# A change to a kernel

A Trainium2 kernel in Tile. Each change is traced through the code before it is run; then its result is given, and at the end why.

## The inputs

From the reference program:

~~~python
D_MODEL = 1024
BATCH = 1
SEQ = 512
DEPTH = 2
CTX_LEN = 256
GRID_W = 64
HEAD_DIM = 64
ATTN_HEADS = 8
ATTN_KV_HEADS = 2
ATTN_GROUP = ATTN_HEADS // ATTN_KV_HEADS
WINDOW = 128
ATTN_BLOCK = 128
RET_HEADS = 8
RET_DK = 64
RET_DV = 64
RET_CHUNK = 128
FOURIER_GROUPS = 4
FOURIER_DIM = 128
ATTN_WIDTH = ATTN_HEADS * HEAD_DIM
KV_WIDTH = ATTN_KV_HEADS * HEAD_DIM
RET_QK_WIDTH = RET_HEADS * RET_DK
RET_WIDTH = RET_HEADS * RET_DV
FOURIER_WIDTH = FOURIER_GROUPS * FOURIER_DIM
N_BRANCH = 3
IN_WIDTHS = (ATTN_WIDTH, KV_WIDTH, KV_WIDTH, RET_QK_WIDTH, RET_QK_WIDTH, RET_WIDTH, RET_WIDTH, FOURIER_WIDTH, N_BRANCH * D_MODEL)
IN_COLS = sum(IN_WIDTHS)
N_GROUPS = 4
EXPERTS_PER_GROUP = 8
N_EXPERTS = N_GROUPS * EXPERTS_PER_GROUP
TOP_K = 2
EXPERT_HIDDEN = 512
MOE_BLOCK = 128
ROPE_BASE = 10000.0
NORM_EPS = 1e-6
GN_EPS = 1e-5
kernel_name = "hybrid_flow_backbone"
F32 = jnp.float32
_drawn_inputs = setup_inputs
def setup_inputs(seed: int = 0) -> dict:
    key = jax.random.key(seed)
    ks = jax.random.split(key, 24)
    D = D_MODEL
    nrm = lambda k, shape, s: jax.random.normal(k, shape, F32) * s
    base_logit = jnp.asarray(np.log(2.0 ** (5 + np.arange(RET_HEADS)) - 1.0).astype(np.float32))
    return {
        'x': nrm(ks[0], (BATCH, SEQ, D), 1.0),
        'c': nrm(ks[1], (BATCH, D), 1.0),
        'ctx': nrm(ks[2], (BATCH, CTX_LEN, D), 1.0),
        'c_ctx': nrm(ks[3], (D,), 1.0),
        'norm_mix': 1.0 + nrm(ks[4], (DEPTH, D), 0.05),
        'norm_ffn': 1.0 + nrm(ks[5], (DEPTH, D), 0.05),
        'w_ada': nrm(ks[6], (DEPTH, D, 6 * D), 0.5 * D ** -0.5),
        'b_ada': nrm(ks[7], (DEPTH, 6 * D), 0.02),
        'w_in': nrm(ks[8], (DEPTH, D, IN_COLS), D ** -0.5),
        'attn_sink': nrm(ks[9], (DEPTH, ATTN_HEADS), 0.5),
        'ret_decay_fwd': base_logit[None, :] + nrm(ks[10], (DEPTH, RET_HEADS), 0.1),
        'ret_decay_bwd': base_logit[None, :] + nrm(ks[11], (DEPTH, RET_HEADS), 0.1),
        'w_branch_attn': nrm(ks[12], (DEPTH, ATTN_WIDTH, D), ATTN_WIDTH ** -0.5),
        'w_branch_fourier': nrm(ks[13], (DEPTH, FOURIER_WIDTH, D), FOURIER_WIDTH ** -0.5),
        'w_branch_ret': nrm(ks[14], (DEPTH, RET_WIDTH, D), RET_WIDTH ** -0.5),
        'w_out': nrm(ks[15], (DEPTH, D, D), D ** -0.5),
        'w_router_group': nrm(ks[16], (DEPTH, D, N_GROUPS), D ** -0.5),
        'b_router_group': nrm(ks[17], (DEPTH, N_GROUPS), 0.01),
        'w_router_expert': nrm(ks[18], (DEPTH, D, N_EXPERTS), D ** -0.5),
        'b_router_expert': nrm(ks[19], (DEPTH, N_EXPERTS), 0.01),
        'w_exp_gate': nrm(ks[20], (DEPTH, N_EXPERTS, D, EXPERT_HIDDEN), D ** -0.5),
        'w_exp_up': nrm(ks[21], (DEPTH, N_EXPERTS, D, EXPERT_HIDDEN), D ** -0.5),
        'w_exp_down': nrm(ks[22], (DEPTH, N_EXPERTS, EXPERT_HIDDEN, D), EXPERT_HIDDEN ** -0.5),
        'norm_final': 1.0 + nrm(ks[23], (D,), 0.05),
    }
def setup_inputs(seed=0):
    import zlib
    import numpy as np
    out = dict(_drawn_inputs(seed))
    spreads = {}
    factors = {'attn_sink': 25.303, 'b_router_group': 35.15, 'b_router_expert': 6.661}
    for name, (base, spread) in spreads.items():
        noise = np.random.default_rng([zlib.crc32(name.encode()), seed]).standard_normal(out[name].shape)
        drawn = base * np.exp(spread * noise) if base else spread * noise
        out[name] = __import__('jax').numpy.asarray(drawn.astype(out[name].dtype))
    for name, factor in factors.items():
        out[name] = (out[name] * factor).astype(out[name].dtype)
    return out
~~~

## The kernel

This version passes the check below. Parts that the changes do not touch are left out, as marked.

~~~python
import math
from contextlib import ExitStack
import numpy as np
import concourse.bass as bass
import concourse.tile as tile
from concourse import mybir
from concourse._compat import with_exitstack
F32 = mybir.dt.float32
R32 = mybir.dt.float32r
I32 = mybir.dt.int32
U32 = mybir.dt.uint32
AF = mybir.ActivationFunctionType
OP = mybir.AluOpType
AX = mybir.AxisListType
ET = mybir.EngineType
PSUM = bass.MemoryType.PSUM
DRAM = bass.MemoryType.DRAM
D = 1024
NT = 6
SYNC = mybir.DependencyInfo(mybir.DependencyClass.Sync, mybir.DependencyReason.DATA)
T = 768
NE = 32
NEG = -1.0e30
BIG = 4194304.0
NSL = (1, 2)
SLOTS = ([1] * 31 + [2], [1] * 31 + [2])
T1_CA, T1_SA, T1_CR, T1_SR = 0, 512, 1024, 1536
T1_KA, T1_VA, T1_CEN = 0, 768, 1536
M_5, M_2, M_MID = 0, 128, 640
T2_LAT, T2_CTX, T2_CF, T2_ALT, T2_ALTC, T2_ROW, T2_ROWC, T2_N = 0, 1024, 1280, 1536, 1540, 1542, 1799, 1928
CP, _o = {}, 0
for _k, _n in (("ident", 128), ("tri", 128), ("iota1", 64), ("iota0", 32), ("i64", 16), ("kcon", 96), ("tok2", 6),
               ("hbm2", 2), ("zc", 2), ("bo", 2)):
    CP[_k] = (_o, _o + _n)
    _o += _n
T3_E1, T3_E2, T3_XF, T3_XB = 0, 128, 256, 384
def bcast_rows(ap_row, n, p=128):
    return bass.AP(tensor=ap_row.tensor, offset=ap_row.offset, ap=[[0, p], [1, n]])
def bmid(ap, n):
    return ap.unsqueeze(1).broadcast_to([ap.shape[0], n, ap.shape[1]])
def blast(ap, n):
    k = len(ap.shape)
    return ap.unsqueeze(k).broadcast_to(list(ap.shape) + [n])
@with_exitstack
def tile_backbone(ctx: ExitStack, tc: tile.TileContext, a: dict, out: bass.AP, stop=None, dbg=None):
    nc = tc.nc
    PE, ACT, DVE, POOL, SP = nc.tensor, nc.scalar, nc.vector, nc.gpsimd, nc.sync
    big = ctx.enter_context(tc.tile_pool(name="big", bufs=20))
    raws = ctx.enter_context(tc.tile_pool(name="raws", bufs=4))
    hls = ctx.enter_context(tc.tile_pool(name="hls", bufs=3))
    w2 = ctx.enter_context(tc.tile_pool(name="w2", bufs=7))
    cst = ctx.enter_context(tc.tile_pool(name="cst", bufs=1))
    sm = ctx.enter_context(tc.tile_pool(name="sm", bufs=2))
    psmm = ctx.enter_context(tc.tile_pool(name="psmm", bufs=3, space=PSUM))
    pssc = ctx.enter_context(tc.tile_pool(name="pssc", bufs=2, space=PSUM))
    pstr = ctx.enter_context(tc.tile_pool(name="pstr", bufs=2, space=PSUM))
    psov = ctx.enter_context(tc.tile_pool(name="psov", bufs=1, space=PSUM))
    drp = ctx.enter_context(tc.tile_pool(name="drp", bufs=1, space=DRAM))
    cnt = [0]
    def nm(s):
        cnt[0] += 1
        return f"{s}_{cnt[0]}"
    def unit(name, dtype=F32, n=2048):
        return big.tile([128, n], dtype, name=nm(name), tag="c8")
    def W2(name, n=512, dtype=F32):
        return w2.tile([128, n], dtype, name=nm(name), tag="w2")
    def ps(pool, tag):
        return pool.tile([128, 512], F32, name=nm(tag), tag=tag)
    def psm():
        return ps(psmm, "mm")
    def pss():
        return ps(pssc, "sc")
    def pst():
        return ps(pstr, "tr")
    def pso():
        return ps(psov, "ov")
    def small(n, name, dtype=F32, bufs=2):
        return sm.tile([128, n], dtype, name=nm(name), tag=name, bufs=bufs)
    def const(n, name, src=None, dtype=F32):
        t = cst.tile([128, n], dtype, name=name)
        if src is not None:
            SP.dma_start(t, src)
        return t
    mod_d = drp.tile([2, 2, 6144], F32, name="mod_d")
    h2_d = [drp.tile([2 * n, 512], F32, name=f"h2_d{n}") for n in (768, 512)]
    y_d = [drp.tile([4 * n, 512], F32, name=f"y_d{n}") for n in (768, 512)]
    x_d = drp.tile([512, 1024], F32, name="x_d")
# ... lines 88 to 93 left out
    for i, src in enumerate((a["x"][0:256, :], a["x"][256:512, :], a["ctx"])):
        ACT.dma_start(xin[i].rearrange("p (t c) -> p t c", t=2), src.rearrange("(t p) c -> p t c", p=128))
    ident, tri, iota1, iota0, i64 = (cp[:, CP[k][0]:CP[k][1]] for k in ("ident", "tri", "iota1", "iota0", "i64"))
    tok2, hbm2, zc, bo = (cp[:, CP[k][0]:CP[k][1]] for k in ("tok2", "hbm2", "zc", "bo"))
    kcon = cp[:, CP["kcon"][0]:CP["kcon"][1]].rearrange("p (k e) -> p k e", k=3)
    cs = cst.tile([128, 8 * 32], F32, name="cs", tag="V_")
# ... lines 100 to 102 left out
    ACT.activation(cs3[:, :, 0:2], cin.rearrange("p (k m) -> p k m", k=8), AF.Silu)
    ones = const(128, "ones")
    DVE.memset(ones, 1.0)
    mhalf = const(16, "mhalf")
    DVE.memset(mhalf, -0.5)
    def rsqrt(dst, src, n):
        POOL.tensor_tensor(dst, src, mhalf[:, 0:n], op=OP.pow)
    def ada_part(l, q, kc, acc, start, stop):
        w = unit("wada")
        SP.dma_start(w, a["w_ada"][l, q, kc])
        for c in range(4):
            PE.matmul(acc[c * 32:c * 32 + 32, :], cs3[:, kc, :], w[:, c * 512:c * 512 + 512],
                      start=start, stop=stop, skip_group_check=True)
    def ada_finish(l, q, row):
        if q != 1:
# ... lines 118 to 130 left out
    def ada_feature(l, row):
        a1 = const(16, f"a1_{l}")
        b1 = const(16, f"b1_{l}")
        t = pst()
        for s in range(4):
            PE.transpose(t[:, s * 128:s * 128 + 128], row[:, s * 128:s * 128 + 128], ident)
        tv = t.rearrange("p (s w h m) -> p s w h m", s=4, w=2, h=2)
        for st in range(2):
            for w, dst in ((0, b1), (1, a1)):
                dv = dst[:, st * 8:st * 8 + 8].rearrange("p (h s) -> p h s", h=2)
                DVE.tensor_copy(dv, tv[:, :, w, :, st].transpose([0, 2, 1]))
        ab[l] = (a1, b1)
    def ada_now(l, q):
        acc = pso()
        for kc in range(8):
            ada_part(l, q, kc, acc, kc == 0, kc == 7)
        row = cst.tile([128, 512], F32, name=nm("arow"), tag="arow")
        SP.dma_start(row, a["b_ada"][l, q])
        DVE.tensor_tensor(row, acc, row, op=OP.add)
        ada_finish(l, q, row)
    def ada_steps():
        for l, q in ((0, 1), (0, 2), (1, 0), (1, 1)):
            row = cst.tile([128, 512], F32, name=nm("arow"), tag="arow")
            SP.dma_start(row, a["b_ada"][l, q])
            for kc in range(8):
                acc = pso()
                ada_part(l, q, kc, acc, True, True)
                DVE.tensor_tensor(row, acc, row, op=OP.add)
                if kc == 7:
                    ada_finish(l, q, row)
                yield
        row = cst.tile([128, 512], F32, name=nm("arow"), tag="arow")
        SP.dma_start(row, a["b_ada"][1, 2])
        total = unit("total")
        for kc in range(8):
# ... lines 166 to 172 left out
            if kc == 7:
                acc = pso()
                for c in range(4):
                    PE.matmul(acc[c * 32:c * 32 + 32, :], cs[:, 21:53], total[:, c * 512:c * 512 + 512],
                              start=True, stop=True, skip_group_check=True)
                DVE.tensor_tensor(row, acc, row, op=OP.add)
                ada_finish(1, 2, row)
            yield
    ada_it = ada_steps()
    def ada_step():
        next(ada_it, None)
    def mod_bcast(dst, l, st, which):
        SP.dma_start(dst, bcast_rows(mod_d[l, st:st + 1, which * 1024:which * 1024 + 1024], 1024))
    def split_load(src):
        r = raws.tile([128, 512], F32, name=nm("raw"), tag="raw")
        SP.dma_start(r, src)
        hl = hls.tile([128, 2, 512], R32, name=nm("hl"), tag="hl")
        ACT.copy(hl[:, 0], r)
        DVE.tensor_tensor(hl[:, 1], r, hl[:, 0].bitcast(F32), op=OP.subtract)
        return hl
    def split_to(dh, dl, src):
        ACT.copy(dh, src)
        DVE.tensor_tensor(dl, src, dh.bitcast(F32), op=OP.subtract)
# ... lines 196 to 214 left out
    def proj(l, ft, segs):
        w = [split_load(a["w_in"][l, ft, hh]).rearrange("p w (k c) -> p w k c", k=4) for hh in range(2)]
        res = [psm() for _ in segs]
        for hh in range(2):
            for o, (h, lo, n) in list(zip(res, segs))[::-1 if l == 0 else 1]:
                for k in range(4):
                    kc = hh * 4 + k
                    wh, wl = w[hh][:, 0, k, :], w[hh][:, 1, k, :]
                    PE.matmul(o[:, 0:n], wh, h[kc], start=kc == 0, stop=False)
                    PE.matmul(o[:, 0:n], wh, lo[kc], start=False, stop=False)
                    PE.matmul(o[:, 0:n], wl, h[kc], start=False, stop=kc == 7)
        if l == 0:
            ada_step()
# ... lines 228 to 230 left out
        def load(j):
            i, hh = halves[j]
            return split_load(a["w_in"][l, todo[i][0], hh]).rearrange("p w (k c) -> p w k c", k=4)
# ... lines 234 to 253 left out
    SWAP = [(i + 16) % 32 for i in range(32)]
    def rot(dst, p, cos, sin):
        s = W2("shuf")
        DVE.tensor_tensor(dst, p, cos, op=OP.mult)
        DVE.stream_shuffle(s, p, SWAP)
        POOL.tensor_tensor(s, s, sin, op=OP.mult)
        POOL.tensor_tensor(dst, dst, s, op=OP.add)
    def to_tokens(dst, src, segs, by=None):
        for lo, n in segs:
            t = pst()
            for i in range(n):
                if by is None:
                    PE.transpose(t[:, i * 128:i * 128 + 128], src(lo + i), ident)
                else:
                    PE.matmul(t[:, i * 128:i * 128 + 128], src(lo + i), by, start=True, stop=True)
            ACT.copy(dst[:, lo:lo + n, :], t[:, 0:n * 128].rearrange("p (i c) -> p i c", i=n))
# ... lines 270 to 273 left out
        DVE.tensor_tensor(e, e, x, op=OP.max)
        ACT.activation(e, e, AF.Exp, scale=-1.0)
        DVE.tensor_scalar(z, e, 2.0, None, op0=OP.add)
        DVE.reciprocal(z, z)
        DVE.tensor_tensor(z, z, e, op=OP.mult)
        DVE.tensor_tensor(z2, z, z, op=OP.mult)
# ... lines 280 to 283 left out
        DVE.tensor_tensor(p, p, z, op=OP.mult)
        DVE.tensor_scalar(z, x, 0.0, None, op0=OP.min)
        DVE.scalar_tensor_tensor(dst, p, -2.0, z, op0=OP.mult, op1=OP.add)
    decay = {}
    def decay_logs(l):
        dec = small(16, "dec", bufs=1)
        SP.dma_start(dec, bcast_rows(a["dec"][l:l + 1], 16))
        lg = cst.tile([128, 16], F32, name=f"lg{l}", tag="lg")
# ... lines 292 to 297 left out
        lgp = cst.tile([128, 8], F32, name=f"lgp{l}", tag="lgp")
        log_sigmoid(lgp, decp, 8)
        g128 = cst.tile([128, 8], F32, name=f"g128{l}", tag="g128")
        ACT.activation(g128, lgp, AF.Exp, scale=128.0)
        Z = cst.tile([128, 16], F32, name=f"Z{l}", tag="Z")
# ... lines 303 to 305 left out
        DVE.tensor_scalar(Z, Z, 0.125, None, op0=OP.mult)
        sink = cst.tile([128, 8], F32, name=f"sink{l}", tag="sink")
        SP.dma_start(sink, bcast_rows(a["sink"][l:l + 1], 8))
        nsink = cst.tile([128, 8], F32, name=f"nsink{l}", tag="nsink")
        DVE.tensor_scalar(nsink, sink, -1.0, None, op0=OP.mult)
        return lg, lgp, g128, Z, sink, nsink
    def decay_tables(lg, lgp):
# ... lines 313 to 317 left out
        XI = misc[:, 1024:2048].rearrange("p (g d i) -> p g d i", g=4, d=2)
# ... lines 319 to 328 left out
    def layer(l, xt_l, xt_c):
        full = l == 0
        NS = NSL[l]
        TL = [0, 1, 2, 3, 4, 5] if full else [2, 3, 4, 5]
        TN = len(TL) * 128
# ... lines 334 to 340 left out
        CA, SA = rope[:, T1_CA:T1_CA + 512], rope[:, T1_SA:T1_SA + 512]
        CR, SR = rope[:, T1_CR:T1_CR + 512], rope[:, T1_SR:T1_SR + 512]
# ... lines 343 to 350 left out
        def o_tiles(b):
            oT[b] = [unit("oh" + b, R32), unit("ol" + b, R32)]
            if full:
                octx[b] = unit("oc" + b, R32)
        def o_ap(b, w, g, ctx_):
            if ctx_:
                return octx[b][:, (w * 4 + g) * 256:(w * 4 + g) * 256 + 256]
            return oT[b][w][:, g * 512:g * 512 + 512]
# ... lines 359 to 385 left out
        def ret_chain(p, st):
# ... lines 387 to 389 left out
            SD = rb[:, 0:1536].rearrange("p (h t i) -> p h t i", h=2, t=6)
# ... lines 391 to 397 left out
            def inner(lo, n):
                sc = [pss(), pss()]
                for i in range(n):
                    ts = slice((lo + i) * 128, (lo + i) * 128 + 128)
                    for h in range(2):
                        hs = slice(h * 64, h * 64 + 64)
                        PE.matmul(sc[h][:, i * 128:i * 128 + 128], k[hs, ts], q[hs, ts], start=True, stop=True)
                for h in range(2):
                    DVE.tensor_tensor(SD[:, h, lo:lo + n, :], sc[h][:, 0:n * 128].rearrange("p (t i) -> p t i", t=n),
                                      bmid(Dt[:, p * 2 + h, :], n), op=OP.mult)
# ... lines 408 to 480 left out
        def q_ap(g):
            return sa[g % 2][:, 1280:2048]
        def att_q(g, r):
            q = q_ap(g)
            rot(q[:, lsl], r[-1], CA, SA)
            if full:
                ACT.copy(q[:, csl], r[0])
        def att(k, g, qt):
            q = q_ap(g)
            S = sa[k % len(sa)][:, 0:1280].rearrange("p (h n) -> p h n", h=2)
            PT = pa[k % 2][:, 0:1280].rearrange("p (u q) -> p u q", q=128)
# ... lines 492 to 496 left out
            W = nk * 128
# ... lines 498 to 574 left out
        def fou_take(fu, r):
            for o, seg in zip(r, ([csl, lsl] if full else [lsl])):
                ACT.copy(fu[:, seg], o)
        def fou(g, fu, t2):
            fb = unit("fb")
            CF = t2[:, T2_CF:T2_CF + 256]
            def seg(u, N, o0, o1, tc_, talt, trow, c_):
                M = N // 2
                nt = M // 128
                fold = fb[:, o0:o0 + N].rearrange("p (w n) -> p w n", w=2)
                AB = fb[:, o1:o1 + N].rearrange("p (t w c) -> p t w c", t=nt, w=2)
# ... lines 586 to 590 left out
                for i in range(nt):
                    for w in range(2):
                        PE.matmul(o1_[:, (i * 2 + w) * 128:(i * 2 + w) * 128 + 128], fold[:, w, i * 128:i * 128 + 128],
                                  CF[:, w * 128:w * 128 + 128], start=True, stop=True)
                ACT.copy(fb[:, o1:o1 + N], o1_[:, 0:N])
                e, o = pss(), pss()
                PE.matmul(e[:, M + 4:M + 6], CF[:, 0:128], u[:, M:M + 2], start=True, stop=True)
                a_ = small(1, "ss")
                DVE.tensor_copy(a_, e[:, M + 4:M + 5])
                for i in range(nt):
                    PE.matmul(e[:, 0:M], AB[:, i, 0, :], tab[:, i, 0, :], start=i == 0, stop=i == nt - 1,
                              skip_group_check=True)
                for i in range(nt):
                    PE.matmul(e[:, M:M + 2], AB[:, i, 0, :], t2[:, talt + i * 2:talt + i * 2 + 2],
                              start=i == 0, stop=i == nt - 1, skip_group_check=True)
                for i in range(nt):
                    PE.matmul(o[:, 0:M], AB[:, i, 1, :], tab[:, i, 1, :], start=i == 0, stop=i == nt - 1)
# ... lines 608 to 614 left out
                split_to(o_ap("F", 0, g, c_), o_ap("F", 1, g, c_), f)
            seg(fu[:, lsl], 512, 0, 768, T2_LAT, T2_ALT, T2_ROW, False)
            if full:
                seg(fu[:, csl], 256, 512, 1280, T2_CTX, T2_ALTC, T2_ROWC, True)
        def kv():
            pc, pl = proj(l, 16, both)
# ... lines 621 to 657 left out
        tiles = [(18 + g, qsegs, lambda r, g=g: att_q(g, r)) for g in (2, 3)]
        tiles += [(22 + g, qsegs, lambda r, g=g: fou_take(fus[g], r)) for g in (0, 1)]
        with tc.manual_schedule(engines={ET.PE}):
            attention(proj_pieces(l, tiles), 4 * len(tiles))
        o_tiles("F")
        t2 = unit("t2")
        SP.dma_start(t2[:, 0:T2_N], a["t2"])
        def gates(bi, d):
            res = []
            for o in proj(l, 26 + d * 3 + bi, qsegs):
                sg = W2("sg", o.shape[1])
                ACT.activation(sg, o, AF.Sigmoid)
                res.append(sg)
            return res
# ... lines 672 to 690 left out
        for bi, b in enumerate("RAF"):
# ... lines 692 to 697 left out
            for d in range(8):
                gp = ahead.pop(0) if ahead else gates(bi, d)
                w = split_load(a["w_br"][l, bi, d]).rearrange("p w (k c) -> p w k c", k=4)
                srcs = ([(True, 256, yc), (False, 512, yl)] if full else [(False, 512, yl)])
                for sg, (cx_, n, yacc) in zip(gp, srcs):
                    p = psm()
                    for k in range(4):
                        PE.matmul(p[:, 0:n], w[:, 0, k, :], o_ap(b, 0, k, cx_), start=k == 0, stop=False)
                        PE.matmul(p[:, 0:n], w[:, 0, k, :], o_ap(b, 1, k, cx_), start=False, stop=False)
                        PE.matmul(p[:, 0:n], w[:, 1, k, :], o_ap(b, 0, k, cx_), start=False, stop=k == 3)
                    y = yacc[d]
                    if bi == 0:
# ... lines 710 to 734 left out
        wr = cst.tile([128, 8, 40], F32, name=f"wr{l}", tag="wr")
        SP.dma_start(wr, a["w_r"][l])
        br = cst.tile([128, 40], F32, name=f"br{l}", tag="br")
        SP.dma_start(br, bcast_rows(a["b_r"][l:l + 1], 40))
        POH = cst.tile([128, 3, NT, NE], F32, name=f"POH_{l}", tag="arow")
        P1, OH1, OH2 = (POH[:, i] for i in range(3))
        Vs = cst.tile([128, NT, NS, 3], F32, name=f"Vs_{l}", tag="Vs_")
        pw = cst.tile([128, 4, NT], F32, name=f"pw_{l}", tag="pw_")
        Ms = cst.tile([128, NE], F32, name=f"Ms_{l}", tag="Ms_")
        DVE.memset(Ms, 0.0)
        def norm2(t):
            st = 1 if t < 2 else 0
            x = xt[t]
            hb = unit("hb")
            h2, hT = hb[:, 0:1024], hb[:, 1024:2048]
            s2, ss = small(2, "s2"), small(1, "ss")
            ACT.activation(hT[:, 0:768], x[:, 0:768], AF.Square, accum_out=s2[:, 0:1])
            yield
# ... lines 753 to 756 left out
            for hf, E in ((0, DVE), (1, POOL)):
                cs_ = slice(hf * 512, hf * 512 + 512)
                DVE.scalar_tensor_tensor(h2[:, cs_], x[:, cs_], ss, m2[0][st][:, cs_], op0=OP.mult, op1=OP.mult)
                E.tensor_tensor(h2[:, cs_], h2[:, cs_], m2[1][st][:, cs_], op=OP.add)
            r0 = (t - TL[0]) * 256
            POOL.dma_start(h2_d[l][r0:r0 + 256, :].rearrange("(p h) c -> p (h c)", h=2), h2)
            yield
            for hf in range(2):
# ... lines 765 to 767 left out
                ACT.copy(hT[:, hf * 512:hf * 512 + 512], tp)
            rp = pso()
            for k in range(8):
                PE.matmul(rp[:, 0:40], hT[:, k * 128:k * 128 + 128], wr[:, k, :], start=k == 0, stop=k == 7)
            lgt = small(40, "lgt")
            DVE.tensor_tensor(lgt, rp[:, 0:40], br, op=OP.add)
            g8, gi, gf = small(8, "g8"), small(8, "gi", U32), small(1, "gf")
            DVE.max(g8, lgt[:, 0:8])
            DVE.max_index(gi, g8, lgt[:, 0:8])
            DVE.tensor_copy(gf, gi[:, 0:1])
            ng, se, e4 = small(1, "ng"), small(1, "se"), small(4, "e4")
            DVE.tensor_scalar(ng, g8[:, 0:1], -1.0, None, op0=OP.mult)
            ACT.activation(e4, lgt[:, 0:4], AF.Exp, bias=ng, accum_out=se)
            pen = small(4, "pen")
            DVE.tensor_scalar(pen, iota0[:, 0:4], gf, -1.0, op0=OP.is_equal, op1=OP.add)
            DVE.tensor_scalar(pen, pen, -NEG, None, op0=OP.mult)
            lm = small(32, "lm")
            DVE.tensor_tensor(lm.rearrange("p (g e) -> p g e", g=4), lgt[:, 8:40].rearrange("p (g e) -> p g e", g=4),
                              blast(pen, 8), op=OP.add)
            m8, mi, mf = small(8, "m8"), small(8, "mi", U32), small(2, "mf")
            DVE.max(m8, lm)
            DVE.max_index(mi, m8, lm)
            DVE.tensor_copy(mf, mi[:, 0:2])
            oh1, oh2 = OH1[:, t, :], OH2[:, t, :]
            DVE.tensor_scalar(oh1, iota0, mf[:, 0:1], None, op0=OP.is_equal)
            DVE.tensor_scalar(oh2, iota0, mf[:, 1:2], None, op0=OP.is_equal)
            M = small(32, "M")
            DVE.tensor_tensor(M, oh1, oh2, op=OP.add)
            yield
            pp = pso()
            PE.matmul(pp[:, 0:32], tri, M, start=True, stop=False)
            PE.matmul(pp[:, 0:32], ones, Ms, start=False, stop=True)
            DVE.tensor_tensor(P1[:, t, :], pp[:, 0:32], M, op=OP.mult)
            DVE.tensor_tensor(Ms, Ms, M, op=OP.add)
            ow = small(64, "ow", bufs=1).rearrange("p (k e) -> p k e", k=2)
            DVE.tensor_tensor(ow, POH[:, 1:3, t, :], bmid(P1[:, t, :], 2), op=OP.mult)
            DVE.tensor_reduce(pw[:, 0:2, t], ow, axis=AX.X, op=OP.add)
            n0, e2, wa, wb = small(1, "n0"), small(1, "e2"), pw[:, 2, t:t + 1], pw[:, 3, t:t + 1]
            DVE.tensor_scalar(n0, m8[:, 0:1], -1.0, None, op0=OP.mult)
            ACT.activation(e2, m8[:, 1:2], AF.Exp, bias=n0)
            DVE.scalar_tensor_tensor(wa, e2, 1.0, se, op0=OP.add, op1=OP.mult)
            DVE.reciprocal(wa, wa)
            DVE.tensor_tensor(wb, wa, e2, op=OP.mult)
            DVE.tensor_copy(Vs[:, t, :, 0], tok2[:, t - TL[0]:t - TL[0] + 1].broadcast_to([128, NS]))
            DVE.tensor_scalar(Vs[:, t, :, 1], oh2[:, 0:NS], 2.0 * TN, None, op0=OP.mult)
            DVE.tensor_scalar(Vs[:, t, :, 2], oh1[:, 0:NS], wa, None, op0=OP.mult)
            DVE.scalar_tensor_tensor(Vs[:, t, :, 2], oh2[:, 0:NS], wb, Vs[:, t, :, 2], op0=OP.mult, op1=OP.add)
        def wout(qd):
            wq = [unit("wqH", R32).rearrange("p (k c) -> p k c", k=8), unit("wqL", R32).rearrange("p (k c) -> p k c", k=8)]
            for k2 in range(4):
                r = raws.tile([128, 512], F32, name=nm("raw"), tag="raw")
                SP.dma_start(r, a["w_out"][l, qd, k2])
                r3 = r.rearrange("p (k c) -> p k c", k=2)
                ks = slice(k2 * 2, k2 * 2 + 2)
                split_to(wq[0][:, ks, :], wq[1][:, ks, :], r3)
            return wq
        def mix(qd, wq, t):
            H, Lo = yC if t < 2 else yHL
            tsl = slice((t if t < 2 else t - 2) * 128, (t if t < 2 else t - 2) * 128 + 128)
            p = psm()
            for k in range(8):
                PE.matmul(p[:, 0:256], H[k][:, tsl], wq[0][:, k, :], start=k == 0, stop=False)
                PE.matmul(p[:, 0:256], Lo[k][:, tsl], wq[0][:, k, :], start=False, stop=False)
                PE.matmul(p[:, 0:256], H[k][:, tsl], wq[1][:, k, :], start=False, stop=k == 7)
            tmp = W2("yo", 256)
            cs_ = slice(qd * 256, qd * 256 + 256)
            DVE.tensor_tensor(tmp, p[:, 0:256], g1[1 if t < 2 else 0][:, cs_], op=OP.mult)
            POOL.tensor_tensor(xt[t][:, cs_], xt[t][:, cs_], tmp, op=OP.add)
        for qd in range(2):
            wq = wout(qd)
            for t in TL:
                mix(qd, wq, t)
        queue = []
        def wload(e, parts=range(6)):
            res = []
            for j in parts:
                n, j = ("w_gu", j) if j < 4 else ("w_d", j - 4)
                src = a[n][l, e:e + 1] if isinstance(e, int) else a[n][l, bass.ds(e, 1)]
                src = src[0, j // 2] if n == "w_gu" else src[0]
                t = unit(n)
                d = SP.dma_start(t, src[:, (j % 2) * 2048:(j % 2) * 2048 + 2048])
                if len(queue) >= 4:
                    tc.add_manual_dep(d.ins, queue[-4].ins.name, SYNC,
                                      reason="few transfers of weights stand before a gather")
                queue.append(d)
                res.append(t)
            return res
        wq2 = [wout(2), wout(3)]
        early = 0
        first = wload(0, range(early))
        g = {}
        for i in range(len(TL) + 2):
            if i < len(TL):
                t = TL[i]
                mix(2, wq2[0], t)
                g[i] = norm2(t)
                next(g[i])
                mix(3, wq2[1], t)
                next(g[i])
            if 0 <= i - 1 < len(TL):
                next(g[i - 1])
            if i >= 2:
                next(g[i - 2], None)
            n = 6 if i == len(TL) - 1 else early
            first += wload(0, range(early, n))
            early = n
        if dbg is not None and stop == f"x{l}":
            for t in TL:
                SP.dma_start(dbg[1 if t < 2 else 0, :, (t if t < 2 else t - 2) * 1024:][:, 0:1024], xt[t])
            SP.dma_start(dbg[2, :, 0:192], P1.rearrange("p t e -> p (t e)"))
            return None
        t0 = TL[0]
        NP = len(TL)
        PR = cst.tile([128, NT, NE], F32, name=f"PR_{l}", tag="wr")
        V = cst.tile([128, NT, NE, 3], F32, name=f"V_{l}", tag="V_")
        ts = slice(t0, 6)
        DVE.tensor_copy(V[:, ts, :, 0], blast(tok2[:, 0:NP], NE))
        rk = cst.tile([128, 4, NE], F32, name=f"rk_{l}", tag="rk_")
        order, rank, over, boff = (rk[:, i, :] for i in range(4))
        oi = cst.tile([128, NE + 8], I32, name=f"oi_{l}", tag="oi_")
        xgs = []
        for _ in range(3):
            t = hls.tile([128, 2, 512], F32, name=nm("xg"), tag="hl")
            POOL.memset(t, 0.0)
            xgs += [t[:, 0, :], t[:, 1, :]]
        g2u = unit("g2")
        if not full:
            nf = g2u[:, 1024:2048]
            SP.dma_start(nf, bcast_rows(a["nfin"], 1024))
        g2 = {}
        for j, sz in enumerate((64, 32)):
            w = sz * 8
            o = (0, 1024)[j] if full else (0, 512)[j]
            g2[sz] = [g2u[:, o + st * w:o + st * w + w] for st in range(2 if full else 1)]
            for st in range(2 if full else 1):
                for q in range(128 // sz):
                    SP.dma_start(g2[sz][st][q * sz:q * sz + sz, :],
                                 bcast_rows(mod_d[l, st:st + 1, 5120 + q * w:5120 + q * w + w], w, sz))
        def slots(ohs, sz, Ve):
            nb, nq = len(ohs), 128 // sz
            m = 64.0 / sz
            ip = pso()
            for b in range(nb):
                for i in range(NP):
                    for q in range(nq):
                        PE.matmul(ip[q * sz:q * sz + sz, b * 4:b * 4 + 3], ohs[b][:, i * sz:i * sz + sz], Ve(t0 + i),
                                  start=i == 0, stop=i == NP - 1, skip_group_check=True)
            iv = ip[:, 0:nb * 4].rearrange("p (b w) -> p b w", b=nb)
            e0, gfl = small(3, "e0")[:, 0:nb], small(3, "gfl")[:, 0:nb]
            gd, ws = small(6, "gd", I32, bufs=6), small(9, "wsl", bufs=6)
            gi, di = gd[:, 0:nb], gd[:, 3:3 + nb]
            j = sz == 32
            DVE.tensor_scalar(e0, iv[:, :, 0], 0.0, BIG, op0=OP.is_equal, op1=OP.mult)
            DVE.tensor_scalar(gfl, iv[:, :, 0], m, hbm2[:, j:j + 1], op0=OP.mult, op1=OP.add)
            DVE.tensor_tensor(gfl, gfl, e0, op=OP.add)
            DVE.tensor_copy(gi, gfl)
            DVE.scalar_tensor_tensor(di, iv[:, :, 1], m, gfl, op0=OP.mult, op1=OP.add)
            DVE.tensor_copy(ws[:, 0:nb], iv[:, :, 2])
            if full:
                DVE.tensor_scalar(ws[:, 3:3 + nb], iv[:, :, 0], 514.0, None, op0=OP.is_ge)
                DVE.tensor_scalar(ws[:, 6:6 + nb], ws[:, 3:3 + nb], -1.0, 1.0, op0=OP.mult, op1=OP.add)
            return gi, di, ws.rearrange("p (w b) -> p b w", w=3)
        nx = [0]
        def gather(gi, b, sz):
            xg = xgs[nx[0] % 6][:, 0:sz * 8]
            nx[0] += 1
            POOL.indirect_dma_start(out=xg, out_offset=None, in_=h2_d[l].rearrange("r (a c) -> (r a) c", c=sz * 8),
                                    in_offset=bass.IndirectOffsetOnAxis(ap=gi[:, b:b + 1], axis=0),
                                    bounds_check=128 // sz * TN - 1, oob_is_err=False)
            return xg
        def hot(col, o, sz):
            oh = W2("oh", NP * sz)
            DVE.scalar_tensor_tensor(oh.rearrange("p (t s) -> p t s", t=NP), blast(col, sz), -1.0 * o,
                                     bmid(iota1[:, 0:sz], NP), op0=OP.add, op1=OP.is_equal)
            return oh
        def prep(r):
            n = SLOTS[l][r]
            col = (P1 if r < NS else PR)[:, t0:6, r]
            res = []
            for sz, os_ in ((64, range(0, n // 2 * 64, 64)), (32, [n // 2 * 64] * (n % 2))):
                if len(os_):
                    gi, di, ws = slots([hot(col, o, sz) for o in os_], sz, lambda t: (Vs if r < NS else V)[:, t, r, :])
                    res += [(gather(gi, b, sz), sz, di[:, b:b + 1], ws[:, b, :]) for b in range(len(os_))]
            return res
        scat = []
        perm = unit("perm")
        pc = pso()
        PE.matmul(pc[0:32, 0:1], Ms, ones[:, 0:1], start=True, stop=True, skip_group_check=True)
        PE.matmul(pc[0:32, 4:36], ones[:, 0:32], Ms, start=True, stop=True, skip_group_check=True)
        kc, kr, gt, rc = perm[0:32, 0:2], perm[0:32, 32:64], perm[0:32, 64:96], perm[0:32, 2:3]
        DVE.tensor_scalar(kc[:, 1:2], tok2[0:32, 0:1], -0.5, 32.0, op0=OP.mult, op1=OP.add)
        DVE.tensor_copy(kr, kcon[0:32, 0, :])
        for r in range(NS):
            DVE.tensor_scalar(kr[:, 0:r + 1], kr[:, 0:r + 1], 2.0 ** 20, None, op0=OP.add)
            DVE.tensor_scalar(kc[0:r + 1, 1:2], kc[0:r + 1, 1:2], 2.0 ** 20, None, op0=OP.add)
        DVE.scalar_tensor_tensor(kc[:, 0:1], pc[0:32, 0:1], 32.0, kc[:, 1:2], op0=OP.mult, op1=OP.add)
        DVE.scalar_tensor_tensor(kr, pc[0:32, 4:36], 32.0, kr, op0=OP.mult, op1=OP.add)
        DVE.tensor_scalar(gt, kr, kc[:, 0:1], None, op0=OP.is_gt)
        DVE.tensor_reduce(rc, gt, axis=AX.X, op=OP.add)
        ev, cc = perm[0:32, 3:4], perm[0:32, 4:5]
        DVE.tensor_copy(cc, pc[0:32, 0:1])
        DVE.tensor_scalar(ev, tok2[0:32, 0:1], 0.5, -1.0, op0=OP.mult, op1=OP.add)
        rr = perm[0:32, 96:192]
        DVE.tensor_scalar(rr[:, 0:32], iota0[0:32], rc, ev, op0=OP.is_equal, op1=OP.mult)
        DVE.tensor_scalar(rr[:, 32:64], ident[0:32, 0:32], rc, None, op0=OP.mult)
        DVE.tensor_scalar(rr[:, 64:96], iota0[0:32], rc, cc, op0=OP.is_equal, op1=OP.mult)
        pr = pso()
        PE.matmul(pr[:, 0:96], ones[0:32, :], rr, start=True, stop=True)
        DVE.tensor_copy(oi[:, 0:32], pr[:, 0:32])
        DVE.tensor_copy(rk[:, 0:3, :], pr[:, 0:96].rearrange("p (k e) -> p k e", k=3))
        pre = [prep(r) for r in range(NS)]
        w12 = perm[:, 256:640].rearrange("p (k t e) -> p k t e", k=2, t=6)[:, :, ts]
        OH = POH[:, 1:3, ts]
        sh = [128, 2, NP, NE]
        pos = pw[:, 0:2, ts]
        rt2 = small(12, "rt").rearrange("p (k t) -> p k t", k=2)[:, :, ts]
        DVE.tensor_tensor(w12, OH, rank.unsqueeze(1).unsqueeze(1).broadcast_to(sh), op=OP.mult)
        DVE.tensor_reduce(rt2, w12, axis=AX.X, op=OP.add)
        DVE.tensor_tensor(OH, iota0.unsqueeze(1).unsqueeze(1).broadcast_to(sh), blast(rt2, NE), op=OP.is_equal)
        for dst, w in ((PR[:, ts], pos), (V[:, ts, :, 2], pw[:, 2:4, ts])):
            DVE.tensor_tensor(w12, OH, blast(w, NE), op=OP.mult)
            DVE.tensor_tensor(dst, w12[:, 0], w12[:, 1], op=OP.add)
        DVE.tensor_scalar(V[:, ts, :, 1], OH[:, 1], 2.0 * TN, None, op0=OP.mult)
        DVE.tensor_tensor(over, over, kcon[:, 1 + l, :], op=OP.subtract)
        xb = perm[:, 640:640 + 384].rearrange("p (e j) -> p e j", j=12)
        DVE.tensor_tensor(xb, blast(over, 12), bmid(i64[:, 0:12], 32), op=OP.is_gt)
        DVE.tensor_reduce(over, xb, axis=AX.X, op=OP.add)
        DVE.tensor_copy(boff, kcon[:, 1 + l, :])
        tot = small(1, "tot")
        DVE.tensor_reduce(tot, over, axis=AX.X, op=OP.add)
        DVE.tensor_copy(oi[:, 32:33], tot)
        def take(xg, sz):
            nj, nq = sz // 16, 128 // sz
            tp = pst()
            for j in range(nj):
                PE.transpose(tp[:, j * 128:j * 128 + 128], xg[:, j * 128:j * 128 + 128], ident)
            xT = W2("xT", sz * 8)
            xv = xT.rearrange("p (q j s) -> p q j s", q=nq, j=nj)
            tv = tp[:, 0:nj * 128].rearrange("p (j q s) -> p q j s", j=nj, q=nq)
            ACT.copy(xv[:, 0:nq // 2], tv[:, 0:nq // 2])
            DVE.tensor_copy(xv[:, nq // 2:], tv[:, nq // 2:])
            return xT
        def hidden(xT, sz, wg):
            nq, n = 128 // sz, sz * 8
            p1 = psm()
            for k in range(8):
                w = wg[k // 2][:, (k % 2) * 1024:(k % 2) * 1024 + 1024]
                for q in range(nq):
                    PE.matmul(p1[q * sz:q * sz + sz, 0:n], xT[:, k * sz:k * sz + sz], w[:, q * n:q * n + n],
                              start=k == 0, stop=k == 7, skip_group_check=True)
            pv = p1[:, 0:n].rearrange("p (s w c) -> p s w c", w=2, c=128)
            sg = W2("act", n // 2)
# ... lines 1020 to 1023 left out
        def turn(sg, sz):
            n = sz * 4
            tp = pst()
            for j in range(n // 128):
                PE.transpose(tp[:, j * 128:j * 128 + 128], sg[:, j * 128:j * 128 + 128], ident)
            aT = W2("aT", n)
            DVE.tensor_copy(aT, tp[:, 0:n])
            return aT
        def give(aT, sz, wd, di, ws):
            nq, n, ns = 128 // sz, sz * 8, sz // 32
            p2 = psm()
            for k in range(4):
                q_, j = k // ns, k % ns
                w = wd[k // 2][:, (k % 2) * 1024:(k % 2) * 1024 + 1024]
                for q in range(nq):
                    PE.matmul(p2[q * sz:q * sz + sz, 0:n], aT[:, j * 128 + q_ * sz:j * 128 + q_ * sz + sz],
                              w[:, q * n:q * n + n], start=k == 0, stop=k == 3, skip_group_check=True)
            y = raws.tile([128, 512], F32, name=nm("y"), tag="raw")[:, 0:n]
            g = g2[sz][0]
            if full:
                g = W2("g2s", n)
                ACT.activation(g, g2[sz][1], AF.Copy, scale=ws[:, 2:3])
                DVE.scalar_tensor_tensor(g, g2[sz][0], ws[:, 1:2], g, op0=OP.mult, op1=OP.add)
            DVE.scalar_tensor_tensor(y, p2[:, 0:n], ws[:, 0:1], g, op0=OP.mult, op1=OP.mult)
            s = POOL.indirect_dma_start(out=y_d[l].rearrange("r (a c) -> (r a) c", c=n),
                                        out_offset=bass.IndirectOffsetOnAxis(ap=di, axis=0),
                                        in_=y, in_offset=None, bounds_check=256 // sz * TN - 1, oob_is_err=False)
            for o in scat:
                tc.declare_no_dep(s.ins, o.ins, reason="each row of y is one slot's")
            scat.append(s)
        seq, rest = list(range(NS)), list(range(NS, NE))
        while rest:
            seq.append(rest.pop())
            if rest and len(seq) > NS + 3:
                seq.append(rest.pop(0))
        last, xT = None, None
        pre += [prep(r) for r in seq[NS:2]]
        for i, r in enumerate(seq):
            e = r if r < NS else nc.values_load(oi[0:1, r:r + 1], engines=[ET.SP], min_val=0, max_val=NE - 1)
            w = wload(e) if i else first
            wg, wd = w[:4], w[4:]
            blocks = pre.pop(0)
            if max(2, NS) <= i + 2 < NE:
                pre.append(prep(seq[i + 2]))
            for j, (xg, sz, di, ws) in enumerate(blocks):
                if xT is None:
                    xT = take(xg, sz)
                nxt = blocks[j + 1] if j + 1 < len(blocks) else (pre[0][0] if pre else None)
                sg = hidden(xT, sz, wg)
                aT = turn(*last[:2]) if last else None
                xT = take(*nxt[:2]) if nxt else None
                if last:
                    give(aT, *last[1:])
                last = (sg, sz, wd, di, ws)
        give(turn(*last[:2]), *last[1:])
        if full:
            decay[1] = decay_logs(1)
            decay[1] = decay[1], decay_tables(*decay[1][0:2])
        left = nc.values_load(oi[0:1, 32:33], min_val=0, max_val=2 * TN // 64)
        with tc.If(left > 0):
            with tc.For_i(0, left, 1):
                m8, mi, mf = small(8, "m8"), small(8, "mi", U32), small(2, "mf")
                sel, tmp = small(32, "sel", bufs=1), small(32, "M")
                DVE.max(m8, over)
                DVE.max_index(mi, m8, over)
                DVE.tensor_copy(mf[:, 0:1], mi[:, 0:1])
                DVE.tensor_scalar(sel, iota0, mf[:, 0:1], None, op0=OP.is_equal)
                DVE.tensor_tensor(over, over, sel, op=OP.subtract)
                eo = small(2, "eo")
                for j, v in enumerate((order, boff)):
                    DVE.tensor_tensor(tmp, v, sel, op=OP.mult)
                    DVE.tensor_reduce(eo[:, j:j + 1], tmp, axis=AX.X, op=OP.add)
                DVE.scalar_tensor_tensor(boff, sel, 64.0, boff, op0=OP.mult, op1=OP.add)
                DVE.tensor_copy(oi[:, 33:34], eo[:, 0:1])
                w = wload(nc.values_load(oi[0:1, 33:34], engines=[ET.SP], min_val=0, max_val=NE - 1))
                wg, wd = w[:4], w[4:]
                cols = W2("cols")
# ... lines 1101 to 1103 left out
                for v, dst in ((PR[:, ts], pcol[:, ts]), (V[:, ts, :, 1], vc[:, ts, 1]), (V[:, ts, :, 2], vc[:, ts, 2])):
                    DVE.tensor_tensor(vt, v, bmid(sel, NP), op=OP.mult)
                    DVE.tensor_reduce(dst, vt, axis=AX.X, op=OP.add)
                DVE.tensor_copy(vc[:, ts, 0], tok2[:, 0:NP])
                DVE.tensor_scalar(pcol[:, ts], pcol[:, ts], eo[:, 1:2], None, op0=OP.subtract)
                gi, di, ws = slots([hot(pcol[:, ts], 0, 64)], 64, lambda t: vc[:, t, :])
                give(turn(hidden(take(gather(gi, 0, 64), 64), 64, wg), 64), 64, wd, di[:, 0:1], ws[:, 0, :])
        xs = {}
        yv = y_d[l].rearrange("(k r h) c -> r k (h c)", k=2, h=2)
        for t in TL:
            yb = unit("yb").rearrange("p (k c) -> p k c", k=2)
            SP.dma_start(yb, yv[(t - t0) * 128:(t - t0) * 128 + 128])
# ... lines 1116 to 1128 left out
    def rstd_x(x, tmp):
        ss = small(1, "ssn", bufs=6)
        ACT.activation(tmp, x, AF.Square, accum_out=ss)
        DVE.tensor_scalar(ss, ss, 1.0 / D, 1e-6, op0=OP.mult, op1=OP.add)
        rsqrt(ss, ss, 1)
        return ss
# ... lines 1135 to 1138 left out
        DVE.tensor_scalar(xt[t], xt[t], ss, None, op0=OP.mult)
# ... lines 1140 to 1146 left out
def _consts():
# ... lines 1148 to 1151 left out
    def put(k, v):
        cp[:, CP[k][0]:CP[k][1]] = v
    put("ident", np.eye(128))
    put("tri", np.triu(np.ones((128, 128))))
    put("iota1", np.arange(64)[None, :] + 1)
    put("iota0", np.arange(32)[None, :])
    put("i64", np.arange(16)[None, :] * 64)
    kc = np.zeros((3, 32), f)
    kc[0] = 31 - np.arange(32)
    kc[1], kc[2] = 32 * np.array(SLOTS[0]), 32 * np.array(SLOTS[1])
    put("kcon", kc.reshape(1, 96))
    put("tok2", 2 * (np.arange(6)[None, :] * 128 + p + 1))
    put("hbm2", np.concatenate([p // 64 - 2, p // 32 - 4], 1))
    put("zc", np.concatenate([127 - p, p], 1))
# ... lines 1166 to 1168 left out
    cadd = np.zeros((2, 128, 512), f)
    for cc in (2, 3):
        cadd[0, cc * 32:cc * 32 + 2] = 1
    for cc in (0, 1):
        cadd[1, cc * 32:cc * 32 + 2] = 1
    c["cadd"] = cadd
    pos = np.arange(512).astype(f)
    row, col = np.floor(pos / 64).astype(f), (np.arange(512) % 64).astype(f)
    def table(p, n):
        inv = (f(10000.0) ** (-np.arange(n, dtype=f) / f(n))).astype(f)
        ang = (p[:, None] * inv[None, :]).astype(f).astype(np.float64)
        return np.cos(ang).T.astype(f), np.sin(ang).T.astype(f)
    (rc, rs), (cc, cs_), (qc, qs) = table(row, 16), table(col, 16), table(pos, 32)
    CA = np.concatenate([rc, rc, cc, cc] * 2)
    SA = np.concatenate([-rs, rs, -cs_, cs_] * 2)
    CR = np.concatenate([qc[:16], qc[:16], qc[16:], qc[16:]] * 2)
    SR = np.concatenate([-qs[:16], qs[:16], -qs[16:], qs[16:]] * 2)
# ... lines 1186 to 1196 left out
    def dft(n, m, cols):
        k = (np.arange(n)[:, None] * np.arange(cols)[None, :]) % m
        co, si = np.cos(2 * np.pi * k / m), np.sin(2 * np.pi * k / m)
        si[(2 * k) % m == 0] = 0
        return co, si
    tabs, alts, rows = [], [], []
    for N in (512, 256):
        M, q = N // 2, 1 / math.sqrt(N)
# ... lines 1205 to 1209 left out
        rows.append(np.broadcast_to(co[M:M + 1, :] * q, (128, M + 1)))
    cf, sf = dft(128, 128, 128)
    cf = np.concatenate([cf, sf], 1) / math.sqrt(128)
    c["t2"] = np.concatenate(tabs + [cf] + alts + rows, 1).astype(f)
    return c
def _layout(i):
    f = np.float32
    A = {k: np.asarray(v) for k, v in i.items()}
# ... lines 1218 to 1226 left out
    o["b_ada"] = b.reshape(2, 3, 128, 512)
    m = np.ones((2, 2, 4, 32, 512), f)
    m[:, 0, 2:4, 0:2] = A["norm_mix"].reshape(2, 2, 1, 512)
    m[:, 1, 0:2, 0:2] = A["norm_ffn"].reshape(2, 2, 1, 512)
    o["mrow"] = m.reshape(2, 2, 128, 512)
    perm = np.concatenate([np.arange(0, 16), np.arange(32, 48), np.arange(16, 32), np.arange(48, 64)])
    cols = []
    QA, KA, VA, QR, KR, VR, GR, FU, GT = 0, 512, 640, 768, 1280, 1792, 2304, 2816, 3328
    for p in range(4):
        hp = np.concatenate([(2 * p + h) * 64 + perm for h in range(2)])
        cols += [KR + hp, QR + hp, VR + p * 128 + np.arange(128), GR + p * 128 + np.arange(128)]
    cols += [KA + np.arange(128), VA + np.arange(128)]
# ... lines 1239 to 1278 left out
def build(arrays, stop=None):
    import concourse.bacc as _bacc
    nc = _bacc.Bacc("TRN2", target_bir_lowering=False, num_devices=1)
    aps = {}
    for name, v in arrays.items():
        aps[name] = nc.dram_tensor(f"in_{name}_dram", v.shape, mybir.dt.from_np(v.dtype), kind="ExternalInput").ap()
    out = nc.dram_tensor("out_0_dram", (512, 1024), F32, kind="ExternalOutput").ap()
    dbg = None
    if stop is not None:
        dbg = nc.dram_tensor("dbg", (4, 128, 6144), F32, kind="ExternalOutput").ap()
    with tile.TileContext(nc, schedule_with_timeline_sim=True) as tc:
        tile_backbone(tc, aps, out, stop, dbg)
    return nc
def kernel(**inputs):
    from concourse.bass_utils import run_bass_kernel_spmd as _run
    arrays = _layout(inputs)
    nc = build(arrays)
    r = _run(nc, [{f"in_{k}_dram": v for k, v in arrays.items()}], core_ids=[0])
    return r.results[0]["out_0_dram"].reshape(1, 512, 1024)
~~~

## The check

Each version is built for the chip and then run in the instruction-level simulator with its race detector on. The run must end, and the outputs must be finite and agree with the reference within bounds. A version can fail by a data race, a semaphore race, a deadlock, NaN or inf, wrong values, a read of memory that it has not written, or a refusal by the build. The simulator fills memory that was never written with NaN and refuses most reads of bytes that still belong to an earlier tile. Tile gives a tile its slot at its first write; tiles of one tag take their slots in the order in which the code first writes them, while other ready work may be reordered; a deadlock over slots is found when the kernel is built.

## Change 1, to the kernel above

~~~diff
--- before.py
+++ after.py
@@ -23,7 +23,7 @@
 NEG = -1.0e30
 BIG = 4194304.0
 NSL = (1, 2)
-SLOTS = ([1] * 31 + [2], [1] * 31 + [2])
+SLOTS = ([4, 1, 5] + [4] * 3 + [3] * 5 + [2] * 18 + [1] * 3, [2, 2, 1] + [3] * 3 + [2] * 11 + [1] * 15)
 T1_CA, T1_SA, T1_CR, T1_SR = 0, 512, 1024, 1536
 T1_KA, T1_VA, T1_CEN = 0, 768, 1536
 M_5, M_2, M_MID = 0, 128, 640
@@ -793,6 +793,7 @@
             DVE.tensor_scalar(oh2, iota0, mf[:, 1:2], None, op0=OP.is_equal)
             M = small(32, "M")
             DVE.tensor_tensor(M, oh1, oh2, op=OP.add)
+            Mt[t] = M
             yield
             pp = pso()
             PE.matmul(pp[:, 0:32], tri, M, start=True, stop=False)
@@ -852,6 +853,19 @@
                 queue.append(d)
                 res.append(t)
             return res
+        def choose(t):
+            pp, ck = pso(), small(32, "ck", bufs=1)
+            PE.matmul(pp[0:32, 0:32], ones[:, 0:32], Ms, start=True, stop=False)
+            PE.matmul(pp[0:32, 0:32], ones[:, 0:32], Mt[t], start=False, stop=True)
+            DVE.tensor_scalar(ck[0:32], pp[0:32, 0:32], -1.0, None, op0=OP.mult)
+            c8, ci, cf, cn = small(8, "g8"), small(8, "gi", U32), small(1, "cf", bufs=1), small(1, "cn", I32, bufs=1)
+            DVE.max(c8[0:32], ck[0:32, NS:32])
+            DVE.max_index(ci[0:32], c8[0:32], ck[0:32, NS:32])
+            DVE.tensor_copy(cf[0:32], ci[0:32, 0:1])
+            DVE.tensor_scalar(cf[0:32], cf[0:32], float(NS), None, op0=OP.add)
+            DVE.tensor_copy(cn[0:32], cf[0:32])
+            return cf[0:32], cn
+        Mt = {}
         wq2 = [wout(2), wout(3)]
         early = 0
         first = wload(0, range(early))
@@ -868,6 +882,8 @@
                 next(g[i - 1])
             if i >= 2:
                 next(g[i - 2], None)
+            if i == (4 if full else 3):
+                cf, cn = choose(TL[i - 1])
             n = 6 if i == len(TL) - 1 else early
             first += wload(0, range(early, n))
             early = n
@@ -876,6 +892,9 @@
                 SP.dma_start(dbg[1 if t < 2 else 0, :, (t if t < 2 else t - 2) * 1024:][:, 0:1024], xt[t])
             SP.dma_start(dbg[2, :, 0:192], P1.rearrange("p t e -> p (t e)"))
             return None
+        perm, g2u = unit("perm"), unit("g2")
+        few = nc.values_load(cn[0:1, 0:1], engines=[ET.SP], min_val=0, max_val=NE - 1)
+        first = [first] + [wload(e) for e in list(range(1, NS)) + [few]]
         t0 = TL[0]
         NP = len(TL)
         PR = cst.tile([128, NT, NE], F32, name=f"PR_{l}", tag="wr")
@@ -890,7 +909,6 @@
             t = hls.tile([128, 2, 512], F32, name=nm("xg"), tag="hl")
             POOL.memset(t, 0.0)
             xgs += [t[:, 0, :], t[:, 1, :]]
-        g2u = unit("g2")
         if not full:
             nf = g2u[:, 1024:2048]
             SP.dma_start(nf, bcast_rows(a["nfin"], 1024))
@@ -950,7 +968,6 @@
                     res += [(gather(gi, b, sz), sz, di[:, b:b + 1], ws[:, b, :]) for b in range(len(os_))]
             return res
         scat = []
-        perm = unit("perm")
         pc = pso()
         PE.matmul(pc[0:32, 0:1], Ms, ones[:, 0:1], start=True, stop=True, skip_group_check=True)
         PE.matmul(pc[0:32, 4:36], ones[:, 0:32], Ms, start=True, stop=True, skip_group_check=True)
@@ -960,13 +977,17 @@
         for r in range(NS):
             DVE.tensor_scalar(kr[:, 0:r + 1], kr[:, 0:r + 1], 2.0 ** 20, None, op0=OP.add)
             DVE.tensor_scalar(kc[0:r + 1, 1:2], kc[0:r + 1, 1:2], 2.0 ** 20, None, op0=OP.add)
+        ev, cc, bp = perm[0:32, 3:4], perm[0:32, 4:5], perm[0:32, 192:225]
+        DVE.tensor_scalar(ev, tok2[0:32, 0:1], 0.5, -1.0, op0=OP.mult, op1=OP.add)
+        DVE.tensor_scalar(bp[:, 0:32], iota0[0:32], cf, 2.0 ** 19, op0=OP.is_equal, op1=OP.mult)
+        DVE.tensor_scalar(bp[:, 32:33], ev, cf, 2.0 ** 19, op0=OP.is_equal, op1=OP.mult)
+        DVE.tensor_tensor(kr, kr, bp[:, 0:32], op=OP.add)
+        DVE.tensor_tensor(kc[:, 1:2], kc[:, 1:2], bp[:, 32:33], op=OP.add)
         DVE.scalar_tensor_tensor(kc[:, 0:1], pc[0:32, 0:1], 32.0, kc[:, 1:2], op0=OP.mult, op1=OP.add)
         DVE.scalar_tensor_tensor(kr, pc[0:32, 4:36], 32.0, kr, op0=OP.mult, op1=OP.add)
         DVE.tensor_scalar(gt, kr, kc[:, 0:1], None, op0=OP.is_gt)
         DVE.tensor_reduce(rc, gt, axis=AX.X, op=OP.add)
-        ev, cc = perm[0:32, 3:4], perm[0:32, 4:5]
         DVE.tensor_copy(cc, pc[0:32, 0:1])
-        DVE.tensor_scalar(ev, tok2[0:32, 0:1], 0.5, -1.0, op0=OP.mult, op1=OP.add)
         rr = perm[0:32, 96:192]
         DVE.tensor_scalar(rr[:, 0:32], iota0[0:32], rc, ev, op0=OP.is_equal, op1=OP.mult)
         DVE.tensor_scalar(rr[:, 32:64], ident[0:32, 0:32], rc, None, op0=OP.mult)
@@ -1051,7 +1072,7 @@
             for o in scat:
                 tc.declare_no_dep(s.ins, o.ins, reason="each row of y is one slot's")
             scat.append(s)
-        seq, rest = list(range(NS)), list(range(NS, NE))
+        seq, rest = list(range(NS + 1)), list(range(NS + 1, NE))
         while rest:
             seq.append(rest.pop())
             if rest and len(seq) > NS + 3:
@@ -1059,8 +1080,7 @@
         last, xT = None, None
         pre += [prep(r) for r in seq[NS:2]]
         for i, r in enumerate(seq):
-            e = r if r < NS else nc.values_load(oi[0:1, r:r + 1], engines=[ET.SP], min_val=0, max_val=NE - 1)
-            w = wload(e) if i else first
+            w = first[i] if i <= NS else wload(nc.values_load(oi[0:1, r:r + 1], engines=[ET.SP], min_val=0, max_val=NE - 1))
             wg, wd = w[:4], w[4:]
             blocks = pre.pop(0)
             if max(2, NS) <= i + 2 < NE:
~~~

### Trace

1. The hunks, in order.
   - `SLOTS`: new per-rank counts, which set the block sizes in `prep` and `kcon`.
   - `norm2`: `Mt[t] = M` keeps a name on the tile of tag "M" (bufs=2).
   - `choose`: one `pso()` bank (tag "ov", bufs=1), tags "ck", "cf", "cn", "g8", "gi". It reads `Ms` and `Mt`.
   - Tile loop: `choose(TL[i - 1])` at i=4 (layer 0) or i=3 (layer 1).
   - After the loop: the `perm` and `g2u` tile() calls move up, then `few` and `first = [first] + [wload(e) ...]` follow, all of tag "c8" (bufs=20).
   - Ranking: columns `perm[0:32, 192:225]` as `bp`, with `ev` and `cc` named earlier.
   - `seq` starts with NS+1 ranks, and the main loop takes `first[i]` for i <= NS.

2. SLOTS lengths. Layer 0 is 3+3+5+18+3 = 32 and layer 1 is 3+3+11+15 = 32. The `kcon` rows stay 32 wide. n=5 gives 64-wide blocks at 0 and 64 and a 32-wide one at 128. At most nb=2, which fits `small(3, "e0")` and `gd[:, 3:3 + nb]`.

3. Does the six-deep `xgs` rotation overwrite a gather before its `take`? The layer 0 order is 0,1,31,30,29,2,28,3,27,4,..., with block counts 2,1,1,1,1,3,1,2,1,2. When `prep(seq[i + 2])` is traced, the first block of i is already taken, except at i=0. At i=0: 2+1+1 = 4. At the 5-slot rank: 2+1+2 = 5. Both are at most 6, so no gather lands on an untaken one. In layer 1 the ranks 3,28,4 give 1+1+2 = 4.

4. "gd" and "wsl" have bufs=6, and n=3 or n=5 uses two per rank. At i=rank 6 of layer 0: last 1, rank 6 two, rank 24 one, rank 7 two, total 6. Layer 1 at rank 3: 1+2+1+2 = 6. At rank 4: 1+2+1+2 = 6. Exactly enough.

5. Is `Mt[t]` written before `choose`? At i=4, `next(g[3])` is the third advance, which runs to the yield after `Mt[t] = M`. `next(g[2], None)` then finishes `Ms` for tiles 0..2. The fourth tile's M is still live, since its own `pp` matmul comes at i=5, and only then does the second M buffer matter. Layer 1 at i=3 is the same with TL[2]. `Mt = {}` is bound before the first `next`. The later `Ms` update is a write after a tracked read.

6. Operands of `choose`. The two matmuls share one fresh bank with start then stop, and output [32,32] on partitions 0-31. `ck` is [32,32], and `DVE.max` sees 31 or 30 columns. All partitions carry the same sums, so `cf` is the same on 32 partitions. `cn[0:1, 0:1]` is within the written `cn[0:32]`. VectorE alone reads the PSUM bank.

7. Ranking. Keys of ordinary experts are at most 768*32+31 = 24607. The chosen one gets 2^19 = 524288, and experts below NS get at least 2^20. All are exact in fp32. `ev` = 0.5*2(p+1)-1 = p, matching `iota0`, so row and column biases agree and the chosen expert gets rank NS. `bp` at 192:225 lies between `rr` (96:192) and `w12` (256:640). So `first[NS]` holds the weights that rank NS needs.

8. Slots of "c8": does the moved line `perm, g2u = unit("perm"), unit("g2")` reserve two? A slot is given at the first write. The first write of `g2u` is its `SP.dma_start` (`nf` or `g2[sz]`). The first write of `perm` is `DVE.tensor_scalar(kc[:, 1:2], ...)`. Both stand after the new `wload` calls in the code. So the order of first writes is: weights of expert 0, of expert 1 (layer 1), of `few`, then `g2u`, then `perm`. The move reserves nothing.

9. Layer 0 count: 6 + 6 weights, six `xt` tiles of 4 KiB (3 units if two share one), plus 2, is 17 of 20. It fits.

10. Layer 1 count: `list(range(1, NS)) + [few]` is two more loads, so 18 weight tiles. What else is live? `mix` updates `xt[t]` in place and, outside the debug branch, no printed line between there and the `yb` loads stores it. The residual sum needs it at the layer's end (those lines are left out). Could `xt` lie outside "c8"? Four tiles are 16 KiB per partition. The Trainium skill's SBUF page gives about 208 KiB usable. big is 160, raws 8, hls 12 and w2 14, together 194 KiB, leaving 14 KiB that cst and sm must share. 16 KiB does not fit there, and hl, raw and w2 are in rotation. So `xt` holds at least 2 "c8" slots: 18+2 = 20, all of them. `hb`, `wq2` and the broadcasts release theirs, as they do not depend on the new loads.

11. Can a weight slot free itself before `g2u` and `perm` need one? The first release is `wg` of expert 0, after `hidden(xT, sz, wg)`. That needs `take`, which needs `gather`, which needs `gi` from `slots`, which needs `ip = pso()`. For r < NS, `prep` reads only `P1` and `Vs`, so by data alone it would not need `perm`. The bank decides it, though.

12. `pc = pso()` is written before `prep`'s `ip`, and "ov" has one buffer. `pc` is released after its readers, `kc[:, 0:1]`, `kr` and `cc`, all of which write into `perm`. `pr` also stands between and comes from `rr` in `perm`. So `ip` waits on `pc` and `pr`, those on `perm`, and `perm` on a "c8" slot behind `g2u`. That slot waits on `hidden` of expert 0, which waits on `ip`. The cycle is closed. Reordering of ready work does not open it, because order within each tag is fixed.

13. Did the former order avoid it? There, 6 + 2 + `g2u` + `perm` = 10 slots were used before any further `wload`. Later weights came after `pre`, so there was no cycle.

14. Weighing. Ranks, chooser, gather rotation and small tiles hold. The slot cycle in layer 1 occurs on every schedule and is met at build. The remaining doubt is the unseen placement of `xt`, which the byte sum nearly settles. Forecast: a deadlock over the "c8" slots and the single "ov" bank.

Verdict before the run: it deadlocks (chance of passing: 8 in 100).

### Result

The version deadlocked.

~~~text
DeadlockException: Deadlock detected!
Tile g2_2882_17726 (needed by I-17772, InstDMACopy from kernel.py::914) is waiting for a slot of tag 'c8' of pool 'big' (bufs=20); all of that tag's slots are held by w_d_2855_17634, w_d_2856_17636, w_d_2887_17745, w_d_2888_17747, w_d_2893_17757, w_d_2894_17759, w_gu_2851_17626, w_gu_2852_17628, w_gu_2853_17630, w_gu_2854_17632, w_gu_2883_17737, w_gu_2884_17739, w_gu_2885_17741, w_gu_2886_17743, w_gu_2889_17749, w_gu_2890_17751, w_gu_2891_17753, w_gu_2892_17755, xl_2716_16834, xl_2717_16835.
If the tiles on a line above must be live at the same time, raise bufs= for their tag or give some of them another tag.
  line 1315, in kernel: nc = build(arrays)
  line 1309, in build: with tile.TileContext(nc, schedule_with_timeline_sim=True) as tc:
~~~

## Trying a fix

Steps 8 to 12 found this fault. The message's holders are step 10's twenty: eighteen `w_gu`/`w_d` tiles (2851-2856, 2883-2888, 2889-2894) and two `xl`. `g2_2882` waits. The load of `few` must follow the first writes of `g2u` and `perm`.

~~~diff
--- before.py
+++ after.py
@@ -895,5 +895,5 @@
         perm, g2u = unit("perm"), unit("g2")
         few = nc.values_load(cn[0:1, 0:1], engines=[ET.SP], min_val=0, max_val=NE - 1)
-        first = [first] + [wload(e) for e in list(range(1, NS)) + [few]]
+        first = [first] + [wload(e) for e in range(1, NS)]
         t0 = TL[0]
         NP = len(TL)
@@ -974,4 +974,5 @@
         kc, kr, gt, rc = perm[0:32, 0:2], perm[0:32, 32:64], perm[0:32, 64:96], perm[0:32, 2:3]
         DVE.tensor_scalar(kc[:, 1:2], tok2[0:32, 0:1], -0.5, 32.0, op0=OP.mult, op1=OP.add)
+        first.append(wload(few))
         DVE.tensor_copy(kr, kcon[0:32, 0, :])
         for r in range(NS):
~~~

In layer 1, twelve weight tiles, two `xl`, `g2u` and `perm` take 16 slots, and the four `w_gu` tiles of `few` take the rest. Its two `w_d` tiles wait for `hidden` of expert 0, which now needs no later "c8" slot. `first` keeps NS+1 entries in rank order. The "gd" and "wsl" peak of six fits exactly. The main risk is a race or a wrong value in the chooser or ranking, hidden until now by the deadlock. Chance of passing: 80 in 100.

The patched version passed the check.

The run confirms that the later place of `wload(few)` removes the slot cycle; the patched version was not run on a chip. It cures the fault, keeping expert 1's early load. "must follow" is too strong: by the count, with `g2u` still first written before `perm`, only two of the six tiles need to, since 12 + 2 + 4 + 2 = 20, so four could stay ahead. Layer 0, with 17 of 20 by step 9's count, also gives up the earlier place.

## Why change 1 failed

Tile gives a tile its slot at its first write, and tiles of one tag are first written in code order. Before the change, `g2u` and `perm` were first written ahead of every later expert's `wload`, so no later expert's weights could hold the slots that the first release needed. The message names the waiting tile and its holders; the rest of the cycle is read from the code.

On a chip. The build stops while the instructions are being ordered, so no program exists and nothing reaches a chip.

The trace in hindsight. Step 8 decided it, step 10 made the count, and steps 11 and 12 closed the cycle through the "ov" bank. One aside is false: step 5 says that the second M buffer matters only at i=5, but at i=4 `next(g[3])` already writes its M while the M of `g[2]` still waits for its `pp` matmul. Two buffers suffice, and nothing in the forecast rests on it.

Step 10 inferred the place of `xt`, whose allocation is left out, from a byte sum. The message bears it out with two `xl` tiles in `c8`, and shows that `hb` and `wq2` hold no slot there. Step 9's fit is borne out, since the stop has the 18 weight tiles only layer 1 can have. The patched version's pass agrees with the steps on the gather rotation, the small tiles, the chooser and the ranking, which the deadlock had left untested.

To carry over. When loads are moved ahead of other tiles of the same tag, list the tag's tiles by first write rather than by `tile()` call, and count the long-lived ones per layer. Where a tile queued behind the moved loads finds no free slot, check that the next release of a slot needs neither it nor a tile behind it, for example through data, or through another tag, by its order of first writes or because it has run out of slots.
